# An mLSTM and pooling mixer block with adaptive modulation and feed-forward

A Trainium2 kernel in Tile, and a series of changes to it. Each change is traced through the code, then its result is given.

The kernel runs a prompt in blocks of `T = 512` columns and carries eight sample columns beside the first block. Projection weights stream through the two `raw` buffers and are split into high and low `F32R` parts, so that a product becomes three matmuls summed in PSUM. The eight PSUM banks are shared by three tags: `mm` with three, `tr` with two and `ml` with three. Longer side work, such as `sample_heads`, is written as generators that `tick` advances between the main products. The framework orders tile accesses with waits it derives from them, and the start section also asks for program order through `pinned`.

## The inputs

The reference program's inputs, by name, type and shape:

~~~text
x_prompt: float32 [1, 2048, 1024]
x_sample: float32 [8, 1, 1024]
c_prompt: float32 [1, 1024]
c_sample: float32 [8, 1024]
state_C: float32 [1, 8, 4, 128, 128]
state_n: float32 [1, 8, 4, 128]
state_m: float32 [1, 8, 4]
state_pool: float32 [1, 8, 15, 512]
w_ada: float32 [1, 1024, 6144]
b_ada: float32 [1, 6144]
g_pre1: float32 [1, 1024]
g_post1: float32 [1, 1024]
w_in: float32 [1, 1024, 2568]
b_ig: float32 [1, 4]
b_fg: float32 [1, 4]
g_head: float32 [1, 128]
w_pool: float32 [1, 4, 128, 128]
pool_scale: float32 [1, 512]
w_out: float32 [1, 1024, 1024]
g_pre2: float32 [1, 1024]
g_post2: float32 [1, 1024]
w_up: float32 [1, 1024, 4096]
w_down: float32 [1, 4096, 1024]
~~~

## The kernel

This version passes the check below. Parts that the changes do not touch are left out, as marked.

~~~python
from contextlib import ExitStack
import concourse.bass as bass
import concourse.tile as tile
from concourse import mybir
from concourse._compat import with_exitstack
F32 = mybir.dt.float32
F32R = mybir.dt.float32r
BF16 = mybir.dt.bfloat16
I32 = mybir.dt.int32
AF = mybir.ActivationFunctionType
ALU = mybir.AluOpType
AX = mybir.AxisListType
PSUM = bass.MemoryType.PSUM
DRAM = bass.MemoryType.DRAM
P = 128
D = 1024
KT = D // P
H = 4
HD = 128
WM = H * HD
NS = 8
T = 512
NCH = T // P
TS = T + NS
UC = 256
WINDOWS = (2, 4, 8, 16)
BUF = 15
EPS = 1e-6
RSQRT_MAGIC = 1597463007.0
WARM_UP = 10
LOADED = 3
DFF = 4 * D
FG = 4
CHUNK_FF = 1024
class Engine:
    def __init__(self, engine, tc, pinned):
        self.engine, self.tc, self.pinned = engine, tc, pinned
    def __getattr__(self, name):
        op = getattr(self.engine, name)
        def issue(*args, **kwargs):
            ins = op(*args, **kwargs)
            if self.pinned:
                self.tc.keep_in_program_order(ins)
            return ins
        return issue
# ... lines 46 to 53 left out
):
# ... lines 55 to 58 left out
    S = x_prompt.shape[1]
    NB = S // T
# ... lines 61 to 69 left out
    const = ctx.enter_context(tc.tile_pool(name="const", bufs=1))
    acts = ctx.enter_context(tc.tile_pool(name="acts", bufs=3))
    wts = ctx.enter_context(tc.tile_pool(name="wts", bufs=4))
    rows = ctx.enter_context(tc.tile_pool(name="rows", bufs=2))
    small = ctx.enter_context(tc.tile_pool(name="small", bufs=3))
    dram = ctx.enter_context(tc.tile_pool(name="dram", bufs=1, space=DRAM))
    ps = ctx.enter_context(tc.tile_pool(name="ps", bufs=3, space=PSUM))
    def bank(tag, bufs):
        return ps.tile([P, 512], F32, name=tag, tag=tag, bufs=bufs)
    def mm_bank():
        return bank("mm", 3)
    def tr_bank():
        return bank("tr", 2)
    def ml_bank():
        return bank("ml", 3)
    ident = const.tile([P, P], F32, name="ident")
# ... lines 86 to 88 left out
    eps_t = const.tile([P, 1], F32, name="eps_t")
    pool.memset(eps_t, EPS)
    one_t = const.tile([P, 1], F32, name="one_t")
    pool.memset(one_t, 1.0)
    def split(dst_hi, dst_lo, src, hi_eng=None):
        if hi_eng is None or hi_eng is act:
            act.copy(out=dst_hi, in_=src)
        else:
            hi_eng.tensor_copy(out=dst_hi, in_=src)
        dve.tensor_tensor(out=dst_lo, in0=src, in1=dst_hi.bitcast(F32), op=ALU.subtract)
    def fetch_unit(view):
        nk, n = view.shape[1:]
        raw = wts.tile([P, KT, UC], F32, name="raw", bufs=2)
        rv = raw.rearrange("p a b -> p (a b)")[:, :nk * n].rearrange("p (a b) -> p a b", b=n)
        sync.dma_start(out=rv, in_=view)
        return rv
    def split_unit(rv, gates=False):
        nk, n = rv.shape[1:]
        pieces = []
        m = 2 * UC // n
        for i in range(nk // m):
            hi = wts.tile([P, 2, UC + 8], F32R, name="whi", bufs=6)
            lo = wts.tile([P, 2, UC + 8], F32R, name="wlo", bufs=6)
            w = n + (2 * H if gates else 0)
            hv, lv = (t.rearrange("p a b -> p (a b)")[:, :m * w].rearrange("p (a b) -> p a b", b=w)
                      for t in (hi, lo))
            split(hv[:, :, :n], lv[:, :, :n], rv[:, m * i:m * i + m, :])
            if gates:
                pool.tensor_copy(out=hv[:, :, n:], in_=gate_w[0][:, m * i:m * i + m])
                pool.tensor_copy(out=lv[:, :, n:], in_=gate_w[1][:, m * i:m * i + m])
            pieces += [(hv[:, kk], lv[:, kk]) for kk in range(m)]
        return pieces
# ... lines 121 to 127 left out
    folded_d = dram.tile([WM, D], F32, name="folded_d")
    folded_v = folded_d.rearrange("(k p) n -> p k n", p=P)
    def weight_units():
        def cut(view, c0, j=0):
            return view[:, :, c0 + j * UC:c0 + (j + 1) * UC]
        def ada(u):
            return cut(w_ada_v, u * UC)
        def w_out_half(half, hf):
            return w_out_v[:, 4 * half:4 * half + 4, hf * 512:(hf + 1) * 512]
        def beside(units, others):
            others = list(others)
            for unit in units:
                yield unit
                if others:
                    yield others.pop(0)
# ... lines 143 to 163 left out
    def prefetch():
        unit = next(units_ahead, None)
        if unit is not None:
            fetched.append(fetch_unit(unit))
    def next_unit(gates=False):
        unit = split_unit(fetched.pop(0), gates)
        prefetch()
        return unit
    steps = []
    def tick():
        while steps:
            try:
                next(steps[0])
                return
            except StopIteration:
                steps.pop(0)
    def drain():
        while steps:
            tick()
    def proj(jobs, unit, xh, xl, w_stationary, order=None, ticks=0):
        order = order or (range(KT),)
        k_first, k_last = order[0][0], order[-1][-1]
# ... lines 186 to 200 left out
    LOW, HIGH = range(4), range(4, KT)
    def rsqrt_mean(ssq, n, p, w):
        v, vh, t, r = (small.tile([P, w], F32, name=f"rs_{x}{w}")[:p] for x in "vhtr")
        dve.tensor_scalar(out=v, in0=ssq, scalar1=1.0 / n, scalar2=EPS, op0=ALU.mult, op1=ALU.add)
        dve.tensor_scalar(out=vh, in0=v, scalar1=-0.5, scalar2=None, op0=ALU.mult)
        dve.tensor_scalar(out=r.bitcast(I32), in0=v.bitcast(I32), scalar1=-0.5, scalar2=RSQRT_MAGIC,
                          op0=ALU.mult, op1=ALU.add)
        for _ in range(3):
            if w == 1:
                dve.scalar_tensor_tensor(out=t, in0=r, scalar=vh, in1=r, op0=ALU.mult, op1=ALU.mult)
            else:
                dve.tensor_tensor(out=t, in0=r, in1=r, op=ALU.mult)
                dve.tensor_tensor(out=t, in0=t, in1=vh, op=ALU.mult)
            dve.scalar_tensor_tensor(out=r, in0=t, scalar=1.5, in1=r, op0=ALU.add, op1=ALU.mult)
        return r
    NM = NS + 1
    QP = 32
    NR = 3 * QP + NM + 1
    sel = const.tile([NR, NM], F32, name="sel")
# ... lines 220 to 225 left out
    selb = const.tile([NR, P], F32, name="selb")
    pool.tensor_copy(out=selb, in_=sel[:, 0:1].broadcast_to([NR, P]))
    warm = const.tile([P, 1], F32, name="warm")
    act.activation(out=warm, in_=one_t, func=AF.Tanh)
    scT = const.tile([P, KT, QP], F32, name="scT")
    pool.memset(scT, 0.0)
    sh_c = const.tile([P, 2, KT, NM], F32, name="sh_c")
    sc_c = const.tile([P, 2, KT, NM], F32, name="sc_c")
    vcol = const.tile([P, 24], F32, name="vcol")
    ghead = const.tile([P, 1], F32, name="ghead")
    bgate = const.tile([P, 2 * H], F32, name="bgate")
    gate_w = [const.tile([P, KT, 2 * H], F32R, name=f"gate_w{i}") for i in range(2)]
    pscale = vcol[:, 16:20]
    def mod(raw, rt):
        mp = mm_bank()[:, :UC]
        for k0 in range(0, KT, 4):
            for j in range(4):
                pe.matmul(mp[j * QP:(j + 1) * QP], lhsT=scT[:, k0 + j], rhs=raw[:, k0 + j],
                          start=k0 == 0, stop=k0 == KT - 4)
        act.copy(out=rt[:NR - 1], in_=mp[:NR - 1])
    def mod_load(u):
        raw = fetched.pop(0)
        rt = small.tile([NR, UC], F32, name="rt", bufs=2)
        sync.dma_start(out=rt[NR - 1:], in_=b_ada[:, u * UC:(u + 1) * UC])
        prefetch()
        return raw, rt
    def cols_out(part, c0, rt):
        n = rt.shape[-1] // P
        cp = tr_bank()
        for j in range(n):
            pe.matmul(cp[:, j * NM:(j + 1) * NM], lhsT=rt[:, j * P:(j + 1) * P], rhs=sel, start=True, stop=True)
        cpv = cp[:, :n * NM].rearrange("p (k n) -> p k n", n=NM)
        k0 = c0 % D // P
        if c0 // D % 3 == 0:
            dve.tensor_copy(out=sh_c[:, part, k0:k0 + n], in_=cpv)
        else:
            g = vcol[:, part * 8 + k0:part * 8 + k0 + n]
            dve.scalar_tensor_tensor(out=sc_c[:, part, k0:k0 + n], in0=cpv, scalar=1.0,
                                     in1=g[:, :, None].broadcast_to([P, n, NM]), op0=ALU.add, op1=ALU.mult)
    def mod_cols(part, u):
        raw, rt = mod_load(u)
        return lambda: mod(raw, rt), lambda: cols_out(part, u * UC, rt)
    ga_sd = dram.tile([2, NS, D], F32, name="ga_sd")
# ... lines 269 to 273 left out
        def outputs():
            bp = tr_bank()
            pe.matmul(bp[:, :UC], lhsT=selb, rhs=rt, start=True, stop=True)
            pe.matmul(bp[:NS, UC:], lhsT=sel[:, 1:NM], rhs=rt, start=True, stop=True)
            dve.tensor_tensor(out=rt[:NS], in0=bp[:NS, UC:], in1=gb[:NS], op=ALU.mult)
            dve.tensor_tensor(out=gb, in0=bp[:, :UC], in1=gb, op=ALU.mult)
            sync.dma_start(out=ga_sd[part, :, c0:c0 + UC], in_=rt[:NS])
        return lambda: mod(raw, rt), outputs
    extras, late = [], []
    def start_extra():
        stages = extras.pop(0)() if extras else None
        def finish():
            while late:
                late.pop()()
            if stages:
                stages[0]()
                late.append(stages[1])
        return finish
    x1_d = dram.tile([S + NS, D], F32, name="x1_d")
    def load_rows(src, p):
        xt = rows.tile([P, D], F32, name="xt", bufs=3)
        sync.dma_start(out=xt[:p], in_=src)
        return xt
    def scale_rows(xt, p, pin=False):
        junk = rows.tile([P, D], BF16, name="junk", bufs=1)
        ssq = small.tile([P, 1], F32, name="ssq")
        square = act.activation(out=junk[:p], in_=xt[:p], func=AF.Square, accum_out=ssq[:p])
        if pin:
            tc.keep_in_program_order(square)
        r = rsqrt_mean(ssq[:p], D, p, 1)
        dve.tensor_scalar(out=xt[:p], in0=xt[:p], scalar1=r, scalar2=None, op0=ALU.mult)
        return xt
    def prenorm(part, tiles, sample):
        xh = [acts.tile([P, 4, TS], F32R, name="hi4") for _ in range(2)]
        xl = [acts.tile([P, 4, TS], F32R, name="lo4") for _ in range(2)]
        steps.append(prenorm_steps(part, tiles, sample, xh, xl))
        return xh, xl
    def prenorm_steps(part, tiles, sample, xh, xl):
# ... lines 312 to 315 left out
        if sample is not None:
# ... lines 317 to 319 left out
            ys = small.tile([P, KT, NS], F32, name="ys", bufs=1)
# ... lines 321 to 325 left out
        for half in range(2):
# ... lines 327 to 330 left out
            for k2 in range(KT // 2):
# ... lines 332 to 336 left out
                for kk in range(2):
                    k = 2 * k2 + kk
                    yt = rows.tile([P, TS // 2], F32, name="yt", bufs=2)[:, :2 * P]
# ... lines 340 to 346 left out
    def post_norm(halves, tmp, p, res, ga, dst):
        xt = rows.tile([P, D], F32, name="xt", bufs=3)
        sync.dma_start(out=xt[:p], in_=res)
        junk = rows.tile([P, D], BF16, name="junk", bufs=1)
        sq = small.tile([P, 2], F32, name="sq2", bufs=5)
# ... lines 352 to 354 left out
        ssq = small.tile([P, 1], F32, name="ssq")
# ... lines 356 to 362 left out
    def finish_norm(scaled, sq, p, x_src, dst, xt=None, by_half=False):
        if xt is None:
            xt = rows.tile([P, D], F32, name="xt", bufs=3)
            sync.dma_start(out=xt[:p], in_=x_src)
        ssq = small.tile([P, 1], F32, name="ssq")
# ... lines 368 to 376 left out
    def x_tiles(b):
        return [x_d[b * T + i * P:b * T + (i + 1) * P] for i in range(NCH)]
    def x1_tiles(b):
        return [x1_d[b * T + i * P:b * T + (i + 1) * P] for i in range(NCH)]
    def y_tiles(b):
        return [y_d[b * T + i * P:b * T + (i + 1) * P] for i in range(NCH)]
    def spans(b):
        return [(0, TS // 2), (TS // 2, TS)] if b == 0 else [(0, T)]
    with tc.tile_pool(name="start", bufs=1) as sp0:
        c_t = sp0.tile([NM, D], F32, name="c_t")
        e_t = sp0.tile([P, KT, NM], F32, name="e_t")
# ... lines 388 to 391 left out
        def load_first(us):
            for u in us:
                raws[u] = sp0.tile([P, KT, UC], F32, name="raw0", bufs=6)
                sync.dma_start(out=raws[u], in_=w_ada_v[:, :, u * UC:(u + 1) * UC])
        xrows = [rows.tile([P, D], F32, name="xt", bufs=3) for _ in range(3)]
        xrows += [sp0.tile([P, D], F32, name=n) for n in ("x3", "xs")]
        def load_x(i):
            sync.dma_start(out=xrows[i][:P if i < NCH else NS], in_=x_tiles(0)[i] if i < NCH else xs_d)
        gate_f = sp0.tile([P, KT, 2 * H], F32, name="gate_f")
        for i in range(NCH + 1):
            load_x(i)
        vec_in = sp0.tile([24, P], F32, name="vec_in")
# ... lines 404 to 408 left out
        bias = sp0.tile([NR, 2 * D], F32, name="bias")
        sync.dma_start(out=bias[NR - 1:], in_=b_ada[:, :2 * D])
        load_first(first[:4])
        v_raw = fetch_unit(w_in_v[:, :, V0:V0 + UC])
        load_first(first[4:6])
        sync.dma_start(out=bgate[:, 0:H], in_=b_ig.broadcast_to([P, H]))
        sync.dma_start(out=bgate[:, H:], in_=b_fg.broadcast_to([P, H]))
        wp = mm_bank()
        v_banks = [ml_bank() for _ in range(3)]
        v_first = [v_banks[i // 2][:, i % 2 * UC:(i % 2 + 1) * UC] for i in range(NCH)] + [v_banks[2][:NS, :UC]]
        def warm_up(n):
            for _ in range(n):
                pe.matmul(wp[:, :P], lhsT=ident, rhs=ident, start=True, stop=True)
        warm_up(WARM_UP)
        cps = tr_bank()
        for k in range(KT):
            pe.transpose(cps[:, k * NM:(k + 1) * NM], c_t[:, k * P:(k + 1) * P], ident[:NM, :NM])
        cv = cps[:, :KT * NM].rearrange("p (k n) -> p k n", n=NM)
        cT = scT[:, :, :NM]
        act.activation(out=e_t, in_=cv, func=AF.Tanh, scale=0.5)
        dve.scalar_tensor_tensor(out=e_t, in0=e_t, scalar=1.0, in1=cv, op0=ALU.add, op1=ALU.mult)
        dve.tensor_scalar(out=cT, in0=e_t, scalar1=0.5, scalar2=None, op0=ALU.mult)
        vps = tr_bank()
        pe.transpose(vps[:, 0:24], vec_in, ident[:24, :24])
        dve.tensor_copy(out=vcol, in_=vps[:, 0:24])
        dve.tensor_scalar(out=ghead, in0=vcol[:, 20:21], scalar1=0.5, scalar2=None, op0=ALU.mult)
        xT = sp0.tile([P, KT, TS], F32, name="xT")
        def square_first(tiles):
            ssq = small.tile([P, H], F32, name="hq")
            pool.memset(ssq, 1.0)
            for n, i in enumerate(tiles):
                p = P if i < NCH else NS
                junk = rows.tile([P, D], BF16, name="junk", bufs=1)
                act.activation(out=junk[:p], in_=xrows[i][:p], func=AF.Square, accum_out=ssq[:p, n:n + 1])
            return ssq
        def scale_first(tiles, ssq):
            r = rsqrt_mean(ssq, D, P, H)
            for n, i in enumerate(tiles):
                p = P if i < NCH else NS
                dve.tensor_scalar(out=xrows[i][:p], in0=xrows[i][:p], scalar1=r[:p, n:n + 1], scalar2=None,
                                  op0=ALU.mult)
        def transpose_first(i):
            p = P if i < NCH else NS
            for hf in range(2):
                tp = tr_bank()[:, :4 * p].rearrange("p (k t) -> p k t", k=4)
                for kk in range(4):
                    k = 4 * hf + kk
                    pe.transpose(tp[:, kk], xrows[i][:p, k * P:(k + 1) * P], ident[:p, :p])
                act.copy(out=xT[:, 4 * hf:4 * hf + 4, i * P:i * P + p], in_=tp)
        xh0 = [acts.tile([P, 4, TS], F32R, name="hi4") for _ in range(2)]
        xl0 = [acts.tile([P, 4, TS], F32R, name="lo4") for _ in range(2)]
        def modulate(k):
            y = xT[:, k, :T]
            act.activation(out=y, in_=y, func=AF.Identity, scale=sc_c[:, 0, k, 0:1], bias=sh_c[:, 0, k, 0:1])
            y = xT[:, k, T:]
            pool.tensor_tensor(out=y, in0=y, in1=sc_c[:, 0, k, 1:NM], op=ALU.mult)
            pool.tensor_tensor(out=y, in0=y, in1=sh_c[:, 0, k, 1:NM], op=ALU.add)
            split(xh0[k // 4][:, k % 4], xl0[k // 4][:, k % 4], xT[:, k], hi_eng=dve)
        def v_pair(i):
            modulate(2 * i)
            modulate(2 * i + 1)
            yield
            unit = split_unit(v_raw[:, 2 * i:2 * i + 2])
            yield
            for t, out in enumerate(v_first):
                a, p = (t * P, P) if t < NCH else (T, NS)
                for k in (2 * i, 2 * i + 1):
                    (wh, wl), mh, ml = unit[k % 2], *(x[k // 4][:, k % 4, a:a + p] for x in (xh0, xl0))
                    for n, (l, r) in enumerate([(mh, wh), (mh, wl), (ml, wh)]):
                        pe.matmul(out, lhsT=l, rhs=r, start=k == n == 0 and t % 2 == 0,
                                  stop=k == KT - 1 and n == 2 and (t % 2 == 1 or t == NCH))
        pairs = [(first[i], first[i + 1]) for i in range(0, len(first), 2)]
        def rt_of(u):
            return bias[:, u * UC:(u + 1) * UC]
        def cols(i, which):
            u = pairs[i][which]
            cols_out(0, u * UC, rt_of(u))
        pinned.append(True)
        early, rest = range(2), range(2, NCH + 1)
        v = [v_pair(i) for i in range(len(pairs))]
        def mods(i, which):
            u = pairs[i][which]
            mod(raws[u], rt_of(u))
        ssq = square_first(early)
        scale_first(early, ssq)
        ssq = square_first(rest)
        for t in early:
            transpose_first(t)
        scale_first(rest, ssq)
        for t in rest:
            transpose_first(t)
        def mod_pair(i):
            for which in range(2):
                mods(i, which)
            for which in range(2):
                cols(i, which)
        mod_pair(0)
        load_first(first[6:])
        sync.dma_start(out=gate_f, in_=w_in_v[:, :, G0:U0])
        next(v[0], None)
        mods(1, 0)
        mods(1, 1)
        cols(1, 0)
        cols(1, 1)
        next(v[0], None)
        next(v[1], None)
        mods(2, 0)
        next(v[0], None)
        next(v[1], None)
        mods(2, 1)
        cols(2, 0)
        cols(2, 1)
        next(v[1], None)
        next(v[2], None)
        next(v[2], None)
        mods(3, 0)
        mods(3, 1)
        cols(3, 0)
        cols(3, 1)
        next(v[2], None)
        next(v[3], None)
        next(v[3], None)
        next(v[3], None)
        pinned.clear()
        split(*gate_w, gate_f)
        prefetch()
        prefetch()
        x_cur = (xh0, xl0)
    with tc.tile_pool(name="p1c", bufs=1) as p1c, tc.tile_pool(name="p1", bufs=1) as p1:
        selh = p1c.tile([36, H, P], F32R, name="selh")
        selh_f = p1.tile([36, H, P], F32, name="kw", bufs=2)
# ... lines 540 to 544 left out
        e127 = p1c.tile([P, P], F32, name="e127")
# ... lines 546 to 548 left out
        ones8 = p1c.tile([NS, P], F32, name="ones8")
        pool.memset(ones8, 1.0)
        zrow = p1c.tile([H, P], F32, name="zrow")
# ... lines 552 to 554 left out
        for i in range(2):
            rhl = p1c.tile([36, P], F32R, name=f"rhl{i}")
            dve.tensor_copy(out=rhl, in_=selh_f[:, 0])
            rhls.append(rhl)
            quad = p1c.tile([68, P], F32, name=f"quad{i}")
            pool.memset(quad, 0.0)
            quads.append(quad)
        wpl = p1.tile([P, H, HD], F32, name="kw", bufs=2)
        sync.dma_start(out=wpl, in_=w_pool[0].rearrange("g c d -> c g d"))
        wp_t = p1c.tile([P, H, P], F32, name="wp_t")
# ... lines 565 to 569 left out
        def fold(hf):
            raw = fetched.pop(0)
            prefetch()
            def product():
                for g in range(H):
                    fp = mm_bank()
                    pe.matmul(fp, lhsT=wp_t[:, g], rhs=raw[:, g], start=True, stop=True)
                    act.copy(out=raw[:, g], in_=fp)
            def store():
                sync.dma_start(out=folded_v[:, :, hf * 512:(hf + 1) * 512], in_=raw)
            return product, store
        icnt = p1c.tile([P, H, 16], F32, name="icnt")
# ... lines 582 to 585 left out
        msel = p1c.tile([NS * BUF, H, NS], F32, name="msel")
# ... lines 587 to 592 left out
        C = p1c.tile([P, H, HD + 1], F32, name="C")
        pool.memset(C, 0.0)
        m_init = p1c.tile([H, 1], F32, name="m_init")
        pool.memset(m_init, 0.0)
        ucar = p1c.tile([P, H, BUF], F32, name="ucar")
        pool.memset(ucar, 0.0)
        vt = p1c.tile([P, NCH, H, HD + 1], F32, name="vt")
        pool.memset(vt[:, :, :, HD:], 1.0)
        vs = p1c.tile([NS, H, HD + 1], F32, name="vs")
        pool.memset(vs[:, :, HD:], 1.0)
        gs = p1c.tile([NS, 2 * H], F32, name="gs")
        ga_b = [p1c.tile([P, 512], F32, name=f"ga1b{i}") for i in range(2)]
        def logsig(out, x, p, shape):
            e = small.tile([P] + shape, F32, name="lse")[:p]
            dve.scalar_tensor_tensor(out=e, in0=x, scalar=-1.0, in1=x, op0=ALU.mult, op1=ALU.max)
            act.activation(out=e, in_=e, func=AF.Exp, scale=-1.0)
            act.activation(out=e, in_=e, func=AF.Ln, bias=one_t[:p])
            dve.scalar_tensor_tensor(out=out, in0=x, scalar=0.0, in1=e, op0=ALU.min, op1=ALU.subtract)
        def head_out(num, em, p, hv, junk):
            nd = small.tile([P, H], F32, name="nd")[:p]
            den = num[:, :, HD]
            dve.scalar_tensor_tensor(out=nd, in0=den, scalar=-1.0, in1=em, op0=ALU.mult, op1=ALU.max)
            dve.tensor_tensor(out=nd, in0=nd, in1=den, op=ALU.max)
            dve.reciprocal(out=nd, in_=nd)
            dve.tensor_tensor(out=hv, in0=num[:, :, :HD], in1=nd[:, :, None].broadcast_to([p, H, HD]), op=ALU.mult)
            hq = small.tile([P, H], F32, name="hq")[:p]
            for h in range(H):
                act.activation(out=junk[:, h], in_=hv[:, h], func=AF.Square, accum_out=hq[:, h:h + 1])
            r = rsqrt_mean(hq, HD, p, H)
            pool.tensor_tensor(out=hv, in0=hv, in1=r[:, :, None].broadcast_to([p, H, HD]), op=ALU.mult)
        def head_mix(hv, p, sig, mh, ml, a):
            tp = tr_bank()[:, :H * p].rearrange("p (h t) -> p h t", h=H)
            for h in range(H):
                pe.transpose(tp[:, h], hv[:, h], ident[:p, :p])
            mx = p1.tile([P, H, P], F32, name="mx", bufs=1)[:, :, :p]
            dve.scalar_tensor_tensor(out=mx, in0=sig[:, :, a:a + p], scalar=1.0, in1=tp, op0=ALU.add, op1=ALU.mult)
            act.activation(out=mh[:, :, a:a + p], in_=mx, func=AF.Copy, scale=ghead)
            dve.scalar_tensor_tensor(out=ml[:, :, a:a + p], in0=mx, scalar=ghead,
                                     in1=mh[:, :, a:a + p].bitcast(F32), op0=ALU.mult, op1=ALU.subtract)
        def sample_heads(q, k, hvs):
            sm = p1.tile([NS, H], F32, name="s_m")
            sync.dma_start(out=sm, in_=state_m[0])
            lf = small.tile([NS, H], F32, name="s_lf")
            logsig(lf, gs[:, H:], NS, [H])
            ig = gs[:, :H]
            g = p1.tile([NS, H], F32, name="s_g")
            dve.tensor_tensor(out=g, in0=lf, in1=sm, op=ALU.add)
            m = p1.tile([NS, H], F32, name="s_mn")
            dve.tensor_tensor(out=m, in0=g, in1=ig, op=ALU.max)
            sync.dma_start(out=m_sample[0], in_=m)
            w = p1.tile([NS, H], F32, name="s_w")
            dve.tensor_tensor(out=w, in0=ig, in1=m, op=ALU.subtract)
            act.activation(out=w, in_=w, func=AF.Exp)
            a = p1.tile([NS, H], F32, name="s_a")
            dve.tensor_tensor(out=a, in0=g, in1=m, op=ALU.subtract)
            act.activation(out=a, in_=a, func=AF.Exp)
            em = p1.tile([NS, H], F32, name="s_em")
            act.activation(out=em, in_=m, func=AF.Exp, scale=-1.0)
            amask = p1.tile([NS, NS, H], F32, name="s_am")
# ... lines 652 to 655 left out
            ab = p1.tile([P, NS, H], F32, name="s_ab")
            act.copy(out=ab, in_=bp[:, :NS * H].rearrange("p (a b) -> p a b", b=H))
            prod = p1.tile([P, H, NS], F32, name="s_prod")
            dve.tensor_tensor(out=prod, in0=q[:, :, T:], in1=k[:, :, T:], op=ALU.mult)
            sp = ml_bank()
            for h in range(H):
                pe.matmul(sp[:NS, h:h + 1], lhsT=prod[:, h], rhs=one_t, start=True, stop=True)
            s = p1.tile([NS, H], F32, name="s_s")
            dve.tensor_tensor(out=s, in0=sp[:NS, :H], in1=w, op=ALU.mult)
            kp = tr_bank()
            for h in range(H):
                pe.transpose(kp[:NS, h * HD:(h + 1) * HD], k[:, h, T:], ident)
            quarters = [slice(h * QP, h * QP + NS) for h in range(H)]
            kw = p1.tile([P, H, HD], F32, name="kw", bufs=2)[:NS]
            dve.tensor_tensor(out=kw, in0=kp[:NS].rearrange("p (h d) -> p h d", h=H),
                              in1=w[:, :, None].broadcast_to([NS, H, HD]), op=ALU.mult)
            aq = p1.tile([3 * QP + NS, 1], F32, name="s_aq")
            for h, at in enumerate(quarters):
                dve.tensor_copy(out=aq[at], in_=a[:, h:h + 1])
            qm = p1.tile([P, NS, H, NS], F32, name="s_qm")
            pool.memset(qm, 0.0)
            for b in range(NS):
                dve.tensor_copy(out=qm[:, b, :, b], in_=q[:, :, T + b])
            nt = p1.tile([NS * H, HD], F32, name="s_nt")
            sync.dma_start(out=nt, in_=state_n[0].rearrange("b h d -> (b h) d"))
            npz = tr_bank()
            pe.transpose(npz[:, :NS * H], nt, ident[:NS * H, :NS * H])
            nT = p1.tile([P, NS, H], F32, name="s_nT")
            dve.tensor_copy(out=nT, in_=npz[:, :NS * H].rearrange("p (a b) -> p a b", b=H))
            n1 = p1.tile([P, NS, H], F32, name="s_n1")
            num = p1.tile([P, H, HD + 1], F32, name="num", bufs=2)[:NS]
            yield
            room = [acts.tile([P, 4, TS], F32R, name=n) for n in ("hi4", "lo4")]
            slots = [t.rearrange("p a b -> p (a b)").bitcast(F32)[:, :16 * (HD + 1)]
                     .rearrange("p (s h e) -> p s h e", s=4, h=4)[:, i] for t in room for i in range(4)]
            def load(b):
                sync.dma_start(out=slots[b][:, :, :HD], in_=state_C[0, b].rearrange("h d e -> d h e"))
            for b in range(LOADED):
                load(b)
            def ready(b):
                if b + LOADED < NS:
                    load(b + LOADED)
                dve.tensor_copy(out=slots[b][:, :, HD], in_=nT[:, b])
                km = p1.tile([P, H, HD + 1], F32, name="w", bufs=2)[:NS, :, :HD]
                dve.tensor_scalar(out=km, in0=kw, scalar1=ident[:NS, b:b + 1], scalar2=None, op0=ALU.mult)
                return km
            coming = ready(0)
            qc = ml_bank()[:, :HD + 1]
            for b in range(NS):
                ct, km = slots[b], coming
                if b + 1 < NS:
                    coming = ready(b + 1)
                for h, at in enumerate(quarters):
                    pe.matmul(qc[at], lhsT=qm[:, b, h], rhs=ct[:, h], start=b == 0, stop=b == NS - 1)
                ups = [ml_bank()[:, :2 * (HD + 1)].rearrange("p (g e) -> p g e", g=2) for _ in range(2)]
                for h in range(H):
                    pe.matmul(ups[h // 2][:, h % 2], lhsT=km[:, h], rhs=vs[:, h], start=h % 2 == 0, stop=h % 2 == 1)
                for h in range(H):
                    dve.scalar_tensor_tensor(out=ct[:, h], in0=ct[:, h], scalar=ab[:, b, h:h + 1],
                                             in1=ups[h // 2][:, h % 2], op0=ALU.mult, op1=ALU.add)
                sync.dma_start(out=C_sample[0, b].rearrange("h d e -> d h e"), in_=ct[:, :, :HD])
                dve.tensor_copy(out=n1[:, b], in_=ct[:, :, HD])
                yield
            for h, at in enumerate(quarters):
                act.activation(out=num[:, h], in_=qc[at], func=AF.Copy, scale=aq[at])
                dve.scalar_tensor_tensor(out=num[:, h], in0=vs[:, h], scalar=s[:, h:h + 1], in1=num[:, h],
                                         op0=ALU.mult, op1=ALU.add)
            np2 = tr_bank()
            pe.transpose(np2[:NS * H, :HD], n1.rearrange("p a b -> p (a b)"), ident)
            nts = p1.tile([NS * H, HD], F32, name="s_nt")
            act.copy(out=nts, in_=np2[:NS * H, :HD])
            sync.dma_start(out=n_sample[0].rearrange("b h d -> (b h) d"), in_=nts)
            hv = num[:, :, :HD]
            head_out(num, em, NS, hv, p1.tile([P, H, HD], F32, name="kw", bufs=2)[:NS])
            hvs.append(hv)
        for b in range(NB):
            extras += [(lambda u=u: mod_rows(0, u, g_post1, ga_b)) if u in GA1 else (lambda u=u: mod_cols(1, u))
# ... lines 733 to 737 left out
            gz = p1.tile([P, NCH, 2 * H], F32, name="gz")
            def v_out(j, vp, i, p):
                dst = vt[:, i] if i < NCH else vs
                act.copy(out=dst[:, 2 * j:2 * j + 2, :HD], in_=vp[:, :UC].rearrange("p (h d) -> p h d", h=2))
                if j == 1:
                    dst = gz[:, i] if i < NCH else gs
                    dve.tensor_tensor(out=dst, in0=vp[:, UC:], in1=bgate[:p], op=ALU.add)
# ... lines 745 to 761 left out
            q = p1.tile([P, H, TS], F32, name="q")
            k = p1.tile([P, H, TS], F32, name="k")
            def chunk_gates(c, m_init):
# ... lines 765 to 768 left out
                lf = p1.tile([H, 2, P], F32, name="lf", bufs=1)
                act.copy(out=lf, in_=gp[:H, :2 * P].rearrange("p (a t) -> p a t", a=2))
                lf, ig = lf[:, 0], lf[:, 1]
                mrow = p1.tile([H, P], F32, name="mrow", bufs=2)
                dve.tensor_tensor_scan(mrow, lf, ig, m_init, op0=ALU.add, op1=ALU.max)
                brow = p1.tile([H, P], F32, name="brow", bufs=1)
# ... lines 775 to 797 left out
            def chunk_weights(c):
# ... lines 799 to 802 left out
                ae = small.tile([P, 2, H], F32, name="ae")
                act.activation(out=ae, in_=cp[:, :64].rearrange("p (g x) -> p g x", x=32)[:, :, :H], func=AF.Exp)
                col = small.tile([P, H], F32, name="col")
# ... lines 806 to 809 left out
                w = p1.tile([P, H, HD + 1], F32, name="w", bufs=2)[:, :, :P]
# ... lines 811 to 814 left out
                wl = small.tile([P, H], F32, name="wl")
# ... lines 816 to 823 left out
                kw = p1.tile([P, H, HD], F32, name="kw", bufs=2)
                dve.tensor_tensor(out=kw, in0=kp, in1=wl[:, :, None].broadcast_to([P, H, HD]), op=ALU.mult)
                return w, kw, ae
            def chunk_last(ae):
                lp = ml_bank()
                pe.matmul(lp[:, :H], lhsT=e127, rhs=ae[:, 0], start=True, stop=True)
                al = small.tile([P, H], F32, name="al")
                act.copy(out=al, in_=lp[:, :H])
                return al
            def chunk_heads(c, w, ae):
                t0, t1 = c * P, (c + 1) * P
                num = p1.tile([P, H, HD + 1], F32, name="num", bufs=2)
# ... lines 836 to 849 left out
                hv = p1.tile([P, H, HD], F32, name="hv", bufs=4)
                head_out(num, ae[:, 1], P, hv, num[:, :, :HD])
                hvs.append(hv)
            def chunk_state(c, kw, al):
                for g in range(2):
                    up = ml_bank()[:, :2 * (HD + 1)].rearrange("p (h e) -> p h e", h=2)
                    for hh in range(2):
                        pe.matmul(up[:, hh], lhsT=kw[:, 2 * g + hh], rhs=vt[:, c, 2 * g + hh], start=True, stop=True)
                    for hh in range(2):
                        h = 2 * g + hh
                        dve.scalar_tensor_tensor(out=C[:, h], in0=C[:, h], scalar=al[:, h:h + 1],
                                                 in1=up[:, hh], op0=ALU.mult, op1=ALU.add)
            def chunks(hvs):
                m = ms[1]
                kept = {}
                def weights(c):
                    kept[c] = chunk_weights(c)
                def heads(c):
                    return chunk_heads(c, kept[c][0], kept[c][2])
                def state(c):
                    chunk_state(c, kept[c][1], chunk_last(kept[c][2]))
# ... lines 871 to 896 left out
            sig = p1.tile([P, H, TS], F32, name="sig")
            uext = p1.tile([P, H, BUF + TS], F32, name="uext")
            dve.tensor_copy(out=uext[:, :, :BUF], in_=ucar)
            def u_or_o(dst, off, func, scale, j0=0, j1=2):
                for j in range(j0, j1):
                    unit = next_unit()
                    finish = start_extra()
                    for jj in range(2):
                        for s0, s1 in sps:
                            mp = mm_bank()[:, :s1 - s0]
                            proj([(mp, s0, s1, jj)], unit, xh, xl, True, None, 1 if b == 0 and dst is uext else 2)
                            act.activation(out=dst[:, 2 * j + jj, off + s0:off + s1], in_=mp, func=func, scale=scale)
                    finish()
            u_or_o(uext, BUF, AF.Copy, 1.0)
            mh = [None, p1.tile([P, 4, TS], F32R, name="q")]
            ml = [None, p1.tile([P, 4, TS], F32R, name="k")]
            nw = BUF + T
            if b == 0:
                spool = p1.tile([P, H, P], F32, name="mx", bufs=1)[:NS * BUF]
                sync.dma_start(out=spool, in_=state_pool[0].rearrange("b j (g c) -> (b j) g c", g=H))
            def pool_sums(g):
                win = WINDOWS[g]
                cur = uext[:, g, :nw]
                width = 1
                while width < win:
                    nxt = p1.tile([P, nw], F32, name="ps_a" if width in (1, 4) else "ps_b")
                    lo = 2 * width - 1
                    dve.tensor_tensor(out=nxt[:, lo:], in0=cur[:, lo:], in1=cur[:, lo - width:nw - width], op=ALU.add)
                    cur = nxt
                    width *= 2
                pd = p1.tile([P, TS], F32, name="pd", bufs=2)
                u_now = uext[:, g, BUF:nw]
                dve.scalar_tensor_tensor(out=pd[:, :T], in0=cur[:, BUF:], scalar=1.0 / win, in1=u_now,
                                         op0=ALU.mult, op1=ALU.subtract)
                if b == 0:
                    dve.tensor_tensor(out=pd[:, :16], in0=cur[:, BUF:BUF + 16], in1=icnt[:, g], op=ALU.mult)
                    dve.tensor_tensor(out=pd[:, :16], in0=pd[:, :16], in1=u_now[:, :16], op=ALU.subtract)
                    sp = tr_bank()
                    pe.matmul(sp[:, :NS], lhsT=spool[:, g], rhs=msel[:, g], start=True, stop=True)
                    us = uext[:, g, nw:]
                    dve.tensor_tensor(out=pd[:, T:], in0=sp[:, :NS], in1=us, op=ALU.add)
                    dve.scalar_tensor_tensor(out=pd[:, T:], in0=pd[:, T:], scalar=1.0 / win, in1=us,
                                             op0=ALU.mult, op1=ALU.subtract)
                return pd
            def pool_split(g, pd):
                n = sps[-1][1]
                split(mh[1][:, g, :n], ml[1][:, g, :n], pd[:, :n])
            pds = [pool_sums(g) for g in range(2)]
            u_or_o(sig, 0, AF.Tanh, 0.5, 0, 1)
            for g in range(2):
                pool_split(g, pds[g])
            pds += [pool_sums(g) for g in range(2, H)]
            u_or_o(sig, 0, AF.Tanh, 0.5, 1, 2)
            for g in range(2, H):
                pool_split(g, pds[g])
            if b < NB - 1:
                dve.tensor_copy(out=ucar, in_=uext[:, :, T:T + BUF])
            else:
# ... lines 955 to 957 left out
                ur = p1.tile([P, H, P], F32, name="mx", bufs=1).rearrange("p a b -> p (a b)")[:BUF]
                act.copy(out=ur, in_=up[:BUF])
                sync.dma_start(out=pool_prompt[0, 0], in_=ur)
            if b == 0:
# ... lines 962 to 964 left out
                ur = p1.tile([P, H, P], F32, name="mx", bufs=1).rearrange("p a b -> p (a b)")[:BUF]
# ... lines 966 to 969 left out
            mh[0] = acts.tile([P, 4, TS], F32R, name="hi4")
            ml[0] = acts.tile([P, 4, TS], F32R, name="lo4")
# ... lines 972 to 977 left out
            for c in range(NCH):
                head_mix(hvs[c], P, sig, mh[0], ml[0], c * P)
            if b == 0:
                head_mix(hv_s[0], NS, sig, mh[0], ml[0], T)
            res = []
            for n, w in (("sig", TS), ("uext", BUF + TS)):
                rt = p1.tile([P, H, w], F32, name=n).rearrange("p a b -> p (a b)")
                res += [[rt[:, i * 512:(i + 1) * 512] for i in (0, 1)], [rt[:, i * 512:(i + 1) * 512] for i in (2, 3)]]
            todo = [(i, P, i * P) for i in range(NCH)]
            if b == 0:
                todo.append((NCH, NS, T))
                res.append([p1.tile([P, H, HD], F32, name="hv", bufs=4).rearrange("p a b -> p (a b)")[:NS]
                            for _ in range(2)])
                ga_s = [p1.tile([P, BUF + T], F32, name=n)[:NS, :512] for n in ("ps_a", "ps_b")]
                for hf in range(2):
                    sync.dma_start(out=ga_s[hf], in_=ga_sd[0, :, hf * 512:(hf + 1) * 512])
            sqs = [small.tile([P, 2], F32, name="sq2", bufs=5) for _ in todo]
            for hf in range(2):
                ops = [ml_bank() if n < 3 else mm_bank() for n in range(len(todo))]
                for half in (1, 0):
                    unit = next_unit()
                    for op, (i, p, a) in zip(ops, todo):
                        op = op[:p]
                        for k in range(4):
                            (wh, wl), x_h, x_l = unit[k], mh[half][:, k, a:a + p], ml[half][:, k, a:a + p]
                            for n, (l, r) in enumerate([(x_h, wh), (x_h, wl), (x_l, wh)]):
                                pe.matmul(op, lhsT=l, rhs=r, start=half == 1 and k == n == 0,
                                          stop=half == 0 and k == 3 and n == 2)
                        if hf or half == 0:
                            tick()
                        if half:
                            continue
                        junk = rows.tile([P, D], BF16, name="junk", bufs=1)
                        act.activation(out=junk[:p, :512], in_=op, func=AF.Square, accum_out=sqs[i][:p, hf:hf + 1])
                        ga = ga_b if i < NCH else ga_s
                        dve.tensor_tensor(out=res[i][hf][:p], in0=op, in1=ga[hf][:p], op=ALU.mult)
# ... lines 1014 to 1020 left out
        nf = p1c.tile([H, HD], F32, name="nf")
# ... lines 1022 to 1026 left out
    with tc.tile_pool(name="p2c", bufs=1) as p2c, tc.tile_pool(name="p2", bufs=1) as p2:
        ga_b = [p2c.tile([P, 512], F32, name=f"ga2b{i}") for i in range(2)]
# ... lines 1029 to 1041 left out
        def finish_t(acc):
            for i in range(NCH + 1):
# ... lines 1044 to 1050 left out
                tmp = [p2.tile([P, T], F32, name="tmp", bufs=2)[:p] for _ in range(2)]
                if i < NCH:
                    post_norm(halves, tmp, P, x1_tiles(0)[i], ga_b, y_tiles(0)[i])
                else:
                    ga_s = [p2.tile([NS, 512], F32, name=f"ga2s{h}") for h in range(2)]
# ... lines 1056 to 1058 left out
        def down_rows(b, c, fh, fl, acc):
            last = c == DFF // CHUNK_FF - 1
            if last:
                res = []
                if b == NB - 1:
                    for n in ("hi4", "lo4"):
                        xr = acts.tile([P, 4, TS], F32R, name=n).rearrange("p a b -> p (a b)").bitcast(F32)
# ... lines 1066 to 1068 left out
            sqs = [small.tile([P, 2], F32, name="sq2", bufs=5) for _ in range(NCH)] if last else None
            for hf in range(2):
                mps = [ml_bank() for _ in range(3)] + [mm_bank()]
                for kk in range(2):
                    k0 = c * KT + 4 * kk
                    unit = next_unit()
                    for i in range(NCH):
# ... lines 1076 to 1089 left out
                        if last:
                            junk = rows.tile([P, D], BF16, name="junk", bufs=1)
# ... lines 1092 to 1097 left out
        for b in range(NB):
            xh, xl = x_cur
            sps = spans(b)
            acc = [p2.tile([P, TS], F32, name=f"acc{j}") for j in range(KT)]
            for c in range(DFF // CHUNK_FF):
                fh, fl = [], []
                for g in range(2):
                    fp = acts if (2 * c + g) % 4 == 0 else p2
                    fh.append(fp.tile([P, 4, TS], F32R, name="hi4", bufs=3))
                    fl.append(fp.tile([P, 4, TS], F32R, name="lo4", bufs=3))
                    for j in range(2):
# ... lines 1109 to 1113 left out
                        for i in range(0, len(todo), n):
                            jobs = [(mm_bank()[:, :s1 - s0], s0, s1, jj) for s0, s1, jj in todo[i:i + n]]
                            proj(jobs, unit, xh, xl, True, (LOW, HIGH) if f0 == 0 else None)
                            for mp, s0, s1, jj in jobs:
                                if b == 0 and f0 == 0:
                                    rt = ft = rows.tile([P, TS // 2], F32, name="yt", bufs=2)[:, :s1 - s0]
                                else:
                                    rt, ft = (p2.tile([P, T], F32, name=n, bufs=2)[:, :s1 - s0]
# ... lines 1122 to 1135 left out
_INS = ["x_prompt", "x_sample", "c_prompt", "c_sample", "state_C", "state_n", "state_m", "state_pool",
        "w_ada", "b_ada", "g_pre1", "g_post1", "w_in", "b_ig", "b_fg", "g_head", "w_pool", "pool_scale",
        "w_out", "g_pre2", "g_post2", "w_up", "w_down"]
def _outs(S):
    return [((1, S, D), "float32"), ((NS, 1, D), "float32"), ((1, 1, H, HD, HD), "float32"),
            ((1, 1, H, HD), "float32"), ((1, 1, H), "float32"), ((1, 1, BUF, WM), "float32"),
            ((1, NS, H, HD, HD), "float32"), ((1, NS, H, HD), "float32"), ((1, NS, H), "float32"),
            ((1, NS, BUF, WM), "float32")]
def kernel(**inputs):
# ... lines 1145 to 1151 left out
    for name in _INS:
        a = _np.ascontiguousarray(inputs[name])
        arrays[f"in_{name}_dram"] = a
        args.append(nc.dram_tensor(f"in_{name}_dram", a.shape, _mybir.dt.from_np(a.dtype), kind="ExternalInput").ap())
    outs = _outs(inputs["x_prompt"].shape[1])
    for i, (shape, dtype) in enumerate(outs):
        dt = _mybir.dt.from_np(_np.dtype(dtype))
        args.append(nc.dram_tensor(f"out_{i}_dram", shape, dt, kind="ExternalOutput").ap())
# ... lines 1160 to 1164 left out
~~~

## The check

Each version is built for the chip and then run in the instruction-level simulator with its race detector on. The run must end, and the outputs must be finite and agree with the reference within bounds. A version can fail by a data race (a PSUM bank conflict among them), a semaphore race, a deadlock, NaN or inf, wrong values, a read of memory that it has not written, or a refusal by the build. The simulator fills memory that was never written with NaN and refuses most reads of bytes that still belong to an earlier tile. Tile gives a tile its slot at its first write; tiles of one tag take their slots in the order in which the code first writes them, while other ready work may be reordered; a deadlock over slots is found when the kernel is built.

## Change 1, to the kernel above

This one passes the check and is taken as given; a later change starts from it.

~~~diff
--- before.py
+++ after.py
@@ -416,10 +416,8 @@
         wp = mm_bank()
         v_banks = [ml_bank() for _ in range(3)]
         v_first = [v_banks[i // 2][:, i % 2 * UC:(i % 2 + 1) * UC] for i in range(NCH)] + [v_banks[2][:NS, :UC]]
-        def warm_up(n):
-            for _ in range(n):
-                pe.matmul(wp[:, :P], lhsT=ident, rhs=ident, start=True, stop=True)
-        warm_up(WARM_UP)
+        for _ in range(WARM_UP):
+            pe.matmul(wp[:, :P], lhsT=ident, rhs=ident, start=True, stop=True)
         cps = tr_bank()
         for k in range(KT):
             pe.transpose(cps[:, k * NM:(k + 1) * NM], c_t[:, k * P:(k + 1) * P], ident[:NM, :NM])
~~~

## Change 2, to the kernel above

~~~diff
--- before.py
+++ after.py
@@ -666,11 +666,14 @@
             for h in range(H):
                 pe.transpose(kp[:NS, h * HD:(h + 1) * HD], k[:, h, T:], ident)
             quarters = [slice(h * QP, h * QP + NS) for h in range(H)]
-            kw = p1.tile([P, H, HD], F32, name="kw", bufs=2)[:NS]
-            dve.tensor_tensor(out=kw, in0=kp[:NS].rearrange("p (h d) -> p h d", h=H),
-                              in1=w[:, :, None].broadcast_to([NS, H, HD]), op=ALU.mult)
+            kw = p1.tile([3 * QP + NS, HD], F32, name="s_kw")
+            pool.memset(kw, 0.0)
+            vq = p1.tile([3 * QP + NS, HD + 1], F32, name="s_vq")
             aq = p1.tile([3 * QP + NS, 1], F32, name="s_aq")
             for h, at in enumerate(quarters):
+                dve.tensor_scalar(out=kw[at], in0=kp[:NS, h * HD:(h + 1) * HD], scalar1=w[:, h:h + 1], scalar2=None,
+                                  op0=ALU.mult)
+                dve.tensor_copy(out=vq[at], in_=vs[:, h])
                 dve.tensor_copy(out=aq[at], in_=a[:, h:h + 1])
             qm = p1.tile([P, NS, H, NS], F32, name="s_qm")
             pool.memset(qm, 0.0)
@@ -696,8 +699,8 @@
                 if b + LOADED < NS:
                     load(b + LOADED)
                 dve.tensor_copy(out=slots[b][:, :, HD], in_=nT[:, b])
-                km = p1.tile([P, H, HD + 1], F32, name="w", bufs=2)[:NS, :, :HD]
-                dve.tensor_scalar(out=km, in0=kw, scalar1=ident[:NS, b:b + 1], scalar2=None, op0=ALU.mult)
+                km = small.tile([NR, UC], F32, name="rt", bufs=2)[:3 * QP + NS, :HD]
+                dve.tensor_scalar(out=km, in0=kw, scalar1=sel[:3 * QP + NS, b:b + 1], scalar2=None, op0=ALU.mult)
                 return km
             coming = ready(0)
             qc = ml_bank()[:, :HD + 1]
@@ -708,11 +711,11 @@
                 for h, at in enumerate(quarters):
                     pe.matmul(qc[at], lhsT=qm[:, b, h], rhs=ct[:, h], start=b == 0, stop=b == NS - 1)
                 ups = [ml_bank()[:, :2 * (HD + 1)].rearrange("p (g e) -> p g e", g=2) for _ in range(2)]
-                for h in range(H):
-                    pe.matmul(ups[h // 2][:, h % 2], lhsT=km[:, h], rhs=vs[:, h], start=h % 2 == 0, stop=h % 2 == 1)
+                for h, at in enumerate(quarters):
+                    pe.matmul(ups[h % 2][:, h // 2], lhsT=km[at], rhs=vq[at], start=h < 2, stop=h >= 2)
                 for h in range(H):
                     dve.scalar_tensor_tensor(out=ct[:, h], in0=ct[:, h], scalar=ab[:, b, h:h + 1],
-                                             in1=ups[h // 2][:, h % 2], op0=ALU.mult, op1=ALU.add)
+                                             in1=ups[h % 2][:, h // 2], op0=ALU.mult, op1=ALU.add)
                 sync.dma_start(out=C_sample[0, b].rearrange("h d e -> d h e"), in_=ct[:, :, :HD])
                 dve.tensor_copy(out=n1[:, b], in_=ct[:, :, HD])
                 yield
~~~

The change lays the sample `kw` and a copy of `vs` out by head in 32-partition quarters, takes `km` from the `rt` tag, and regroups the heads in `ups`. Two things are to be checked: whether each `km` can get an `rt` slot beside the tiles `mod_load` holds, and whether `start=h < 2` keeps both heads' products in each bank of `ups` intact.

The `rt` tag has two slots. `mod_load` first writes its tile by the `sync.dma_start` into row `NR - 1`, and later uses such as `cols_out` read no `km`. A `km` is read only by the four `ups` matmuls of its own turn. `ready(b + 1)` is written ahead of those matmuls, but they take nothing from the later `km`, so the slots close no circle.

In `ups[0]`, head 0 writes columns 0 to 128 with `start` set and head 2 writes columns 129 to 257 without it. Head 0 clears the bank's written bits, so head 2 would overwrite; the flags alone are consistent. The operands differ in position, though: `km[at]` and `vq[at]` start at partition 0 for head 0 and at 64 for head 2, eight rows each, hence two row tiles of the array. Both outputs cover all 128 partitions of one bank.

Only head 1's matmul, into `ups[1]`, stands between them, with no wait in the code. The Trainium skill's page "PSUM — Partial Sum Buffer" says different row tiles must not access one bank at once and that software must order them. These two writes race.

Verdict: it fails with a data race.

Result: the version failed with a data race.

~~~text
PsumBankConflict: PSUM bank conflict (core 0): PE WRITE(ml_2442) and the earlier PE WRITE(ml_2442) both use PSUM bank 5, partitions 0-31, and nothing orders them: the earlier instruction is PE instruction #1285 and engine PE is only synchronized with PE instructions through #1249. PSUM collision: two Tensor Engine matmuls from different row tiles (stationary operands at SBUF partitions 0 and 64, tiling mode 32x128) write the same PSUM bank quadrant (partitions 0-127 and 0-127) without ordering. The PE array runs different row tiles of one tiling mode concurrently; on trn2 this is NRT error 1004 (PSUM_COLLISION) at 4 or more fp32 columns per matmul and silently wrong sums at 1-2 columns. Order the two with a semaphore wait, or put them on different banks. (neuron-cc's scheduler fences such pairs, in a pass concourse does not run; Tile serializes the accesses to each PSUM bank.)
[cut]
~~~

## Change 3, on top of change 1

~~~diff
--- before.py
+++ after.py
@@ -462,31 +462,31 @@
             pool.tensor_tensor(out=y, in0=y, in1=sc_c[:, 0, k, 1:NM], op=ALU.mult)
             pool.tensor_tensor(out=y, in0=y, in1=sh_c[:, 0, k, 1:NM], op=ALU.add)
             split(xh0[k // 4][:, k % 4], xl0[k // 4][:, k % 4], xT[:, k], hi_eng=dve)
-        def v_pair(i):
+        def modulate_pair(i):
             modulate(2 * i)
             modulate(2 * i + 1)
-            yield
-            unit = split_unit(v_raw[:, 2 * i:2 * i + 2])
-            yield
+        v_w = {}
+        def split_v(i):
+            v_w[i] = split_unit(v_raw[:, 2 * i:2 * i + 2])
+        def v_products(i):
             for t, out in enumerate(v_first):
                 a, p = (t * P, P) if t < NCH else (T, NS)
                 for k in (2 * i, 2 * i + 1):
-                    (wh, wl), mh, ml = unit[k % 2], *(x[k // 4][:, k % 4, a:a + p] for x in (xh0, xl0))
+                    (wh, wl), mh, ml = v_w[i][k % 2], *(x[k // 4][:, k % 4, a:a + p] for x in (xh0, xl0))
                     for n, (l, r) in enumerate([(mh, wh), (mh, wl), (ml, wh)]):
                         pe.matmul(out, lhsT=l, rhs=r, start=k == n == 0 and t % 2 == 0,
                                   stop=k == KT - 1 and n == 2 and (t % 2 == 1 or t == NCH))
         pairs = [(first[i], first[i + 1]) for i in range(0, len(first), 2)]
         def rt_of(u):
             return bias[:, u * UC:(u + 1) * UC]
-        def cols(i, which):
-            u = pairs[i][which]
-            cols_out(0, u * UC, rt_of(u))
-        pinned.append(True)
-        early, rest = range(2), range(2, NCH + 1)
-        v = [v_pair(i) for i in range(len(pairs))]
         def mods(i, which):
             u = pairs[i][which]
             mod(raws[u], rt_of(u))
+        def cols(i):
+            for u in pairs[i]:
+                cols_out(0, u * UC, rt_of(u))
+        pinned.append(True)
+        early, rest = range(2), range(2, NCH + 1)
         ssq = square_first(early)
         scale_first(early, ssq)
         ssq = square_first(rest)
@@ -495,38 +495,32 @@
         scale_first(rest, ssq)
         for t in rest:
             transpose_first(t)
-        def mod_pair(i):
-            for which in range(2):
-                mods(i, which)
-            for which in range(2):
-                cols(i, which)
-        mod_pair(0)
+        mods(0, 0)
+        mods(0, 1)
+        cols(0)
         load_first(first[6:])
         sync.dma_start(out=gate_f, in_=w_in_v[:, :, G0:U0])
-        next(v[0], None)
+        modulate_pair(0)
         mods(1, 0)
         mods(1, 1)
-        cols(1, 0)
-        cols(1, 1)
-        next(v[0], None)
-        next(v[1], None)
+        cols(1)
+        split_v(0)
+        modulate_pair(1)
         mods(2, 0)
-        next(v[0], None)
-        next(v[1], None)
+        v_products(0)
+        split_v(1)
         mods(2, 1)
-        cols(2, 0)
-        cols(2, 1)
-        next(v[1], None)
-        next(v[2], None)
-        next(v[2], None)
+        cols(2)
+        v_products(1)
+        modulate_pair(2)
+        split_v(2)
         mods(3, 0)
         mods(3, 1)
-        cols(3, 0)
-        cols(3, 1)
-        next(v[2], None)
-        next(v[3], None)
-        next(v[3], None)
-        next(v[3], None)
+        cols(3)
+        v_products(2)
+        modulate_pair(3)
+        split_v(3)
+        v_products(3)
         pinned.clear()
         split(*gate_w, gate_f)
         prefetch()
@@ -618,15 +612,22 @@
                 act.activation(out=junk[:, h], in_=hv[:, h], func=AF.Square, accum_out=hq[:, h:h + 1])
             r = rsqrt_mean(hq, HD, p, H)
             pool.tensor_tensor(out=hv, in0=hv, in1=r[:, :, None].broadcast_to([p, H, HD]), op=ALU.mult)
-        def head_mix(hv, p, sig, mh, ml, a):
+        mix_s = p1.tile([P, KT, QP], F32, name="mix_s")
+        pool.memset(mix_s, 0.0)
+        def gated(hv, p, sig, a):
             tp = tr_bank()[:, :H * p].rearrange("p (h t) -> p h t", h=H)
             for h in range(H):
                 pe.transpose(tp[:, h], hv[:, h], ident[:p, :p])
             mx = p1.tile([P, H, P], F32, name="mx", bufs=1)[:, :, :p]
             dve.scalar_tensor_tensor(out=mx, in0=sig[:, :, a:a + p], scalar=1.0, in1=tp, op0=ALU.add, op1=ALU.mult)
-            act.activation(out=mh[:, :, a:a + p], in_=mx, func=AF.Copy, scale=ghead)
-            dve.scalar_tensor_tensor(out=ml[:, :, a:a + p], in0=mx, scalar=ghead,
-                                     in1=mh[:, :, a:a + p].bitcast(F32), op0=ALU.mult, op1=ALU.subtract)
+            return mx
+        def head_mix(hv, sig, mh, ml, a):
+            mx = gated(hv, P, sig, a)
+            act.activation(out=mh[:, :, a:a + P], in_=mx, func=AF.Copy, scale=ghead)
+            dve.scalar_tensor_tensor(out=ml[:, :, a:a + P], in0=mx, scalar=ghead,
+                                     in1=mh[:, :, a:a + P].bitcast(F32), op0=ALU.mult, op1=ALU.subtract)
+        def head_mix_sample(hv, sig):
+            act.activation(out=mix_s[:, :H, :NS], in_=gated(hv, NS, sig, T), func=AF.Copy, scale=ghead)
         def sample_heads(q, k, hvs):
             sm = p1.tile([NS, H], F32, name="s_m")
             sync.dma_start(out=sm, in_=state_m[0])
@@ -937,8 +938,9 @@
                                              op0=ALU.mult, op1=ALU.subtract)
                 return pd
             def pool_split(g, pd):
-                n = sps[-1][1]
-                split(mh[1][:, g, :n], ml[1][:, g, :n], pd[:, :n])
+                split(mh[1][:, g, :T], ml[1][:, g, :T], pd[:, :T])
+                if b == 0:
+                    dve.tensor_copy(out=mix_s[:, H + g, :NS], in_=pd[:, T:])
             pds = [pool_sums(g) for g in range(2)]
             u_or_o(sig, 0, AF.Tanh, 0.5, 0, 1)
             for g in range(2):
@@ -974,9 +976,9 @@
                 x_cur = prenorm(1, x1_tiles(0), x1_d[S:]) if NB > 1 else None
             tick()
             for c in range(NCH):
-                head_mix(hvs[c], P, sig, mh[0], ml[0], c * P)
+                head_mix(hvs[c], sig, mh[0], ml[0], c * P)
             if b == 0:
-                head_mix(hv_s[0], NS, sig, mh[0], ml[0], T)
+                head_mix_sample(hv_s[0], sig)
             res = []
             for n, w in (("sig", TS), ("uext", BUF + TS)):
                 rt = p1.tile([P, H, w], F32, name=n).rearrange("p a b -> p (a b)")
~~~

The change replaces the generator `v_pair` with three plain functions and sends the sample columns of the mixer output to a new tile, `mix_s`. Two things are to be checked: whether the direct calls keep the order of modulation, split and products that the `next` calls gave, and whether the sample columns that the output products read from `mh` and `ml` have been written.

In the version it starts from, the first `next` on `v[i]` ran the two `modulate` calls, the second `split_unit`, the third the products. With M, S and P for these, the order was M0, S0, M1, P0, S1, P1, M2, S2, P2, M3, S3, P3. The new calls, from `modulate_pair(0)` to `v_products(3)`, give the same list, with `mods` and `cols` in the same gaps. That place holds.

`pool_split` used to write 520 columns for `b == 0`. It now writes `mh[1][:, g, :T]`, columns 0 to 511, and copies the other eight into `mix_s`. The output loop still has `todo.append((NCH, NS, T))` and reads `mh[half][:, k, a:a + p]` with `a` 512 and `p` 8, half 1 first.

`mh[1]` is a tile named `q` in the one-buffer pool `p1`, so it takes the slot of the earlier `q` of equal size. Columns 512 to 519 still belong to that tile when the sample matmul reads them; a chip would multiply old queries. `mh[0]` also lacks its sample columns, but half 0 comes later.

Verdict: it reads memory that it has not written, or goes out of bounds.

Result: the version read memory that it had not written, or went out of bounds.

~~~text
RuntimeError: Attempt to read data for sbuf tensor q_1970 (id: 214) accessed memory that's potentially conflicting with
  - q_870 (line 761, id: 104)
~~~

## Change 4, to the kernel above

~~~diff
--- before.py
+++ after.py
@@ -450,7 +450,7 @@
         def transpose_first(i):
             p = P if i < NCH else NS
             for hf in range(2):
-                tp = tr_bank()[:, :4 * p].rearrange("p (k t) -> p k t", k=4)
+                tp = ml_bank()[:, :4 * p].rearrange("p (k t) -> p k t", k=4)
                 for kk in range(4):
                     k = 4 * hf + kk
                     pe.transpose(tp[:, kk], xrows[i][:p, k * P:(k + 1) * P], ident[:p, :p])
@@ -461,8 +461,8 @@
             y = xT[:, k, :T]
             act.activation(out=y, in_=y, func=AF.Identity, scale=sc_c[:, 0, k, 0:1], bias=sh_c[:, 0, k, 0:1])
             y = xT[:, k, T:]
-            pool.tensor_tensor(out=y, in0=y, in1=sc_c[:, 0, k, 1:NM], op=ALU.mult)
-            pool.tensor_tensor(out=y, in0=y, in1=sh_c[:, 0, k, 1:NM], op=ALU.add)
+            dve.tensor_tensor(out=y, in0=y, in1=sc_c[:, 0, k, 1:NM], op=ALU.mult)
+            dve.tensor_tensor(out=y, in0=y, in1=sh_c[:, 0, k, 1:NM], op=ALU.add)
             split(xh0[k // 4][:, k % 4], xl0[k // 4][:, k % 4], xT[:, k], hi_eng=dve)
         def v_pair(i):
             modulate(2 * i)
~~~

The change gives the transposes in `transpose_first` banks from `ml_bank` instead of `tr_bank`, and moves the sample multiply and add in `modulate` from `pool` to `dve`. Two things are to be checked: whether those transposes and `v_banks` can share the three `ml` slots in the order of their first writes, and whether `split` reads the sample columns of `xT` only after both `dve` operations.

`v_banks` calls `ml_bank()` three times before `transpose_first` runs, but a slot is given at the first write. The code writes ten transpose tiles, two for each of five row tiles, and only later the first matmul into `v_first[0]`. Each transpose tile is freed by its own `act.copy` into `xT`, which needs only its four transposes, so ten tiles pass through three slots before `v_banks` takes them. In between, `mod` uses `mm` banks and `cols_out` uses `tr` banks. Old transposes cannot enter the sums: at `k == n == 0` the matmuls for `t` 0, 2 and 4 set `start`, clearing each bank's written bits where it is used.

In `modulate`, the multiply and the add update `xT[:, k, T:]` on `dve`, and `split` with `hi_eng=dve` then reads `xT[:, k]`. The Trainium skill's page "VectorE: DVE Perf Modes" says same-engine order alone does not make such a read safe. These accesses overlap on one tile, so the framework tracks each read after write and supplies the semaphore. Both eight-column operands match `y`.

Verdict: it passes the check.

Result: the version passed the check.
